# A change to a kernel

A Trainium2 kernel in raw Bass. Each change is traced through the code before it is run; then its result is given, and at the end why.

## The inputs

From the reference program:

~~~python
D_MODEL = 1024
BATCH = 1
SEQ = 512
DEPTH = 1
CHUNK = 64
D_MIX = D_MODEL
SSD_HEADS = 8
SSD_HEAD_DIM = 64
SSD_INNER = SSD_HEADS * SSD_HEAD_DIM
SSD_GROUPS = 2
SSD_STATE = 128
CONV_WIDTH = 4
SSD_CONV_DIM = SSD_INNER + 2 * SSD_GROUPS * SSD_STATE
ATT_HEADS = 8
ATT_HEAD_DIM = 64
ATT_INNER = ATT_HEADS * ATT_HEAD_DIM
Q_BLOCK = 128
N_EXPERT_GROUPS = 4
EXPERTS_PER_GROUP = 4
N_EXPERTS = N_EXPERT_GROUPS * EXPERTS_PER_GROUP
TOP_K = 2
D_FF_EXPERT = 512
DEEPNORM_ALPHA = (2.0 * DEPTH) ** 0.25
DEEPNORM_BETA = (8.0 * DEPTH) ** -0.25
LN_EPS = 1e-5
RMS_EPS = 1e-5
IN_SIZES = (SSD_INNER, SSD_CONV_DIM, SSD_HEADS, ATT_INNER, ATT_INNER, ATT_INNER, ATT_HEADS)
D_IN_PROJ = SSD_INNER + SSD_CONV_DIM + SSD_HEADS + 3 * ATT_INNER + ATT_HEADS
DEPTH_2 = 2
N_MIXERS = 2
N_ATTN_LAYERS = (DEPTH_2 + 1) // 2
N_RWKV_LAYERS = DEPTH_2 // 2
DA_HEADS = 8
DA_HEAD_DIM = D_MODEL // (2 * DA_HEADS)
DA_QBLOCK = 128
RW_HEAD = 64
RW_HEADS = D_MODEL // RW_HEAD
RW_GN_EPS = 64e-5
def setup_inputs(seed=0):
    out = dict(first_inputs(seed))
    for name, value in second_inputs(seed + 1).items():
        if name != "x":
            out[name + "_2"] = value
    return out
def setup_inputs(seed=0):
    import zlib
    import numpy as np
    out = dict(_drawn_inputs(seed))
    spreads = {}
    factors = {'conv_b': 3.993,
     'router_group_b': 5.462,
     'router_expert_b': 5.397,
     'attn_subln_g_2': 6.278,
     'rw_w1_2': 8.0,
     'rw_w2_2': 8.0,
     'rw_a0_2': 5.613,
     'rw_k_k_2': 8.0,
     'rw_k_a_2': 8.0,
     'rw_lnx_g_2': 22.646,
     'rw_lnx_b_2': 23.475,
     'moe_rg_b_2': 6.131,
     'moe_re_b_2': 6.286}
    for name, (base, spread) in spreads.items():
        noise = np.random.default_rng([zlib.crc32(name.encode()), seed]).standard_normal(out[name].shape)
        drawn = base * np.exp(spread * noise) if base else spread * noise
        out[name] = __import__('jax').numpy.asarray(drawn.astype(out[name].dtype))
    for name, factor in factors.items():
        out[name] = (out[name] * factor).astype(out[name].dtype)
    return out
~~~

## The kernel

This version passes the check below. Parts that the changes do not touch are left out, as marked.

~~~python
from contextlib import ExitStack
import numpy as np
import concourse.bass as bass
from concourse import mybir
F32 = mybir.dt.float32
I32 = mybir.dt.int32
U32 = mybir.dt.uint32
ALU = mybir.AluOpType
ACT = mybir.ActivationFunctionType
AX = mybir.AxisListType.X
P = 128
T = 512
D = 1024
NT = T // P
NK = D // P
CH = 512
# ... lines 17 to 20 left out
BLK = 32
BUF_BLOCKS = 72
SPARE_BLOCK = 69
AHEAD = 2
HEADS = 8
HD = 64
# ... lines 27 to 33 left out
SCALE = HD ** -0.5
# ... lines 35 to 43 left out
        self.sem = sem
        self.total = 0
    def take(self, n):
        base = self.total
        self.total += n
        return base
class Chain:
    def __init__(self, eng, steps):
        self.eng, self.steps = eng, steps
    def __call__(self, ins):
        self.steps.total += 1
        ins.then_inc(self.steps.sem, 1)
        self.eng.wait_ge(self.steps.sem, self.steps.total)
def build(nc, a, out, stop=None):
    ctx = ExitStack()
    with ctx:
        def sb(name, cols, dt=F32):
            return ctx.enter_context(nc.sbuf_tensor(name, [P, cols], dt))
        def signal(name):
            return Signal(ctx.enter_context(nc.semaphore(name)))
        ring = sb("ring", SLOTS * NK * CH)
        x_tok = sb("x_tok", NT * D)[:, :].rearrange("p (j d) -> p j d", j=NT)
        xt_mem = sb("xt_mem", NK * T)
        xT = xt_mem[:, :].rearrange("p (k t) -> p k t", k=NK)
        arena = sb("arena", 16448)
        rows = sb("rows", 2 * D)
        cst = sb("cst", 8 * P + BLK + 64)
# ... lines 71 to 76 stand in the diff
        ident, mask_qk, upto, before, ones, low_ts, low_st, upto_st = (const(n) for n in range(8))
        iota_f = cst[:, 8 * P:8 * P + BLK]
        cols = cst[:, 8 * P + BLK:8 * P + BLK + 64]
        eps_ln = cols[:, 0:1]
        one_col = cols[:, 1:2]
        eps_gn = cols[:, 2:3]
        def view(mem, at, *shape):
            n = int(np.prod(shape))
            v = mem[:, at:at + n]
            if len(shape) == 2:
                return v.rearrange("p (a b) -> p a b", a=shape[0])
            if len(shape) == 3:
                return v.rearrange("p (a b c) -> p a b c", a=shape[0], b=shape[1])
            return v
        def slot(n):
            return ring[:, n * NK * CH:(n + 1) * NK * CH]
        arrived = [signal(f"chunk_arrived{n}") for n in range(SLOTS)]
        arrived_x = [signal(f"third_expert_{kind}_arrived") for kind in ("first_half", "second_half", "down")]
        loaded = signal("params_loaded")
        x_loaded = signal("x_loaded")
        router_in = signal("router_loaded")
        mixer_params = signal("mixer_params_loaded")
        zeroed = signal("xybuf_zeroed")
        rows_stored = signal("gate_rows_stored")
        rows_spread = signal("gate_rows_spread")
        consts = signal("consts_ready")
        mm = signal("matmuls_done")
        tr = signal("transposes_done")
        ev = signal("act_evacuated")
        padded = signal("queries_padded")
        dve_chain = signal("dve_chain")
        act_chain = signal("act_chain")
        pool_chain = signal("pool_chain")
        scaled = signal("norm_scaled")
        ln_done = signal("norm_done")
        rows_in = [signal(f"expert_rows_gathered{j}") for j in range(NT)]
        stat = signal("variance_ready")
        sq = signal("deviation_ready")
        stored = signal("output_stored")
        pe_a = signal("pe_a_done")
        pe_b = signal("pe_b_done")
# ... lines 118 to 154 left out
                def _(pe):
                    for k in range(NK):
                        for j in range(NT):
                            ins = pe.transpose(ps[:, k, j * P:(j + 1) * P], src(j, k), ident)
                        ins.then_inc(tr.sem, 1)
                @block.scalar
                def _(act):
                    for k in range(0, NK, 2):
                        act.wait_ge(tr.sem, t0 + k + 1)
                        act.activation(dst[:, k, :], ps[:, k, :], ACT.Copy)
                @block.vector
                def _(dve):
                    for k in range(1, NK, 2):
                        dve.wait_ge(tr.sem, t0 + k + 1)
                        dve.tensor_copy(dst[:, k, :], ps[:, k, :])
# ... lines 170 to 172 left out
        mean_var = view(lnx, 0, NT, 4)
        sums = view(lnx, 16, 2, 12)
# ... lines 175 to 177 left out
        def gather_rows(pool, y1, y2, slots_i):
            for j in range(NT):
                for n, y in enumerate((y1, y2)):
                    pool.indirect_dma_start(out=y[:, j, :], out_offset=None, in_=xybuf,
                                            in_offset=bass.IndirectOffsetOnAxis(ap=slots_i[:, n, j:j + 1], axis=0))\
                        .then_inc(rows_in[j].sem, 16)
        def alpha_rows(act, alpha):
            act.preload_act_table(ACT.Sqrt)
            for j in range(NT):
                act.activation(x_tok[:, j, :], x_tok[:, j, :], ACT.Copy, scale=alpha).then_inc(act_a.sem, 1)
        def update_rows(dve, link, j, n0, y1, y2, w1, w2):
            xj, mv = x_tok[:, j, :], mean_var[:, j, :]
            dve.wait_ge(act_a.sem, n0["alpha"] + j + 1)
            dve.wait_ge(rows_in[j].sem, n0["rows"][j] + 32)
# ... lines 192 to 197 left out
            dve.wait_ge(sq.sem, n0["sq"] + j + 1)
            link(dve.reciprocal(mv[:, 3:4], mv[:, 2:3]))
            dve.tensor_scalar(mv[:, 1:2], mv[:, 0:1], mv[:, 3:4], -1.0, ALU.mult, ALU.mult).then_inc(scaled.sem, 1)
        def norm_rows(act, j, n0):
            mv = mean_var[:, j, :]
            act.wait_ge(stat.sem, n0["stat"] + j + 1)
            act.activation(mv[:, 2:3], mv[:, 1:2], ACT.Sqrt, bias=eps_ln).then_inc(sq.sem, 1)
            act.wait_ge(scaled.sem, n0["scales"] + j + 1)
            act.activation(x_tok[:, j, :], x_tok[:, j, :], ACT.Identity, bias=mv[:, 1:2], scale=mv[:, 3:4]).then_inc(ln_done.sem, 1)
        def keep_busy(pe, count):
            for _ in range(count):
                pe.matmul(ps[:, 7, :], ident, cst[:, 0:4 * P], start=True, stop=True)
# ... lines 210 to 216 left out
        def take_rows(act, j, n0):
            for c in range(2):
                act.wait_ge(tr.sem, n0["turned"] + 2 * j + c + 1)
                for k in range(4 * c, 4 * c + 4):
                    ins = act.activation(xT[:, k, j * P:(j + 1) * P], ps[:, 2 * j + c, (k % 4) * P:(k % 4 + 1) * P], ACT.Identity,
                                         scale=g_col[:, k:k + 1], bias=b_col[:, k:k + 1])
# ... lines 223 to 270 left out
                def _(sp):
                    sp.dma_start(x_tok, a["x"][0].rearrange("(j p) d -> p j d", p=P)).then_inc(x_loaded.sem, 16)
                    stream_mixer(sp, 0, 1)
                    sp.wait_ge(x_loaded.sem, l0 + 16)
# ... lines 275 to 341 left out
        EARLY_HEADS = 3
# ... lines 343 to 361 left out
        def in_proj_stage():
# ... lines 363 to 369 left out
            c0, m0, e0, z0 = consts.take(3), mm.take(len(jobs)), ev.take(len(jobs)), dve_a.take(32)
# ... lines 371 to 376 left out
            zeros = view(v_tok.rearrange("p j d -> p (j d)"), 0, D)
            for name, c in chunk_of.items():
                used[first + c] = (mm.sem, m0 + at[name, 3] + 1)
            def evicted(*job):
                return ev.sem, e0 + at[job] + 1
            with nc.Block() as block:
                @block.sync
                def _(sp):
                    sp.wait_ge(mixer_params.sem, params)
                    stream_mixer(sp, first + 1, first + SLOTS)
                    sp.wait_ge(consts.sem, c0 + 3)
                    sp.dma_start(xybuf.rearrange("(r p) d -> p r d", p=P),
                                 zeros.unsqueeze(1).to_broadcast([P, xybuf.shape[0] // P, D])).then_inc(zeroed.sem, 16)
                    stream_mixer(sp, first + SLOTS, first + 8)
                    sp.wait_ge(dve_b.sem, g0 + 1)
                    for n, of in enumerate((gate_c[0:HEADS, :], gate_c[F_ROW:F_ROW + HEADS, :])):
                        sp.dma_start(gate_rows[n, :].rearrange("(h t) -> h t", h=HEADS), of).then_inc(rows_stored.sem, 16)
                    sp.wait_ge(rows_stored.sem, st0 + 32)
                    for n in range(2):
# ... lines 396 to 399 left out
                def _(pool):
                    link = Chain(pool, pool_chain)
                    pool.memset(zeros, 0.0).then_inc(consts.sem, 1)
                    link(pool.memset(xbc[:, :, 0:CONV_W - 1], 0.0))
                    with nc.allow_non_contiguous_dma("one value per partition"):
                        pool.dma_start(coef[0:HEADS, :], a["a_log"][0].unsqueeze(1)).then_inc(loaded.sem, 16)
                        pool.dma_start(gnorm, a["ssd_norm_g"][0].rearrange("(c p) -> p c", p=P)).then_inc(loaded.sem, 16)
                        for e in range(2):
                            pool.dma_start(dskip[e * HD:(e + 1) * HD, :],
                                           a["d_skip"][0].rearrange("(c e) -> e c", e=2)[e, :].partition_broadcast(HD)).then_inc(loaded.sem, 16)
                    pool.wait_ge(mixer_params.sem, params)
                    pool.tensor_tensor(bgate, bgate, sign, ALU.mult).then_inc(consts.sem, 1)
                @block.tensor
                def _(pe):
                    pe.wait_ge(mixer_params.sem, params)
                    pe.transpose(ps[:, 7, 0:P], param_rows, ident).then_inc(tr.sem, 1)
                    for n, (name, j) in enumerate(jobs):
                        if n == 7:
                            pe.wait_ge(consts.sem, c0 + 3)
# ... lines 419 to 453 left out
                        ins.then_inc(mm.sem, 1)
                @block.scalar
                def _(act):
                    link = Chain(act, act_chain)
                    act.wait_ge(tr.sem, t0 + 1)
                    act.activation(param_cols, ps[:, 7, 0:60], ACT.Copy).then_inc(consts.sem, 1)
                    act.wait_ge(consts.sem, c0 + 3)
                    for n, (name, j) in enumerate(jobs):
                        act.wait_ge(mm.sem, m0 + n + 1)
                        bank = ps[:, n % 8, :]
                        if name == "gate":
                            act.activation(gate_u, bank[0:64, :], ACT.Identity, bias=bgate, scale=sign).then_inc(ev.sem, 1)
# ... lines 466 to 469 left out
                            link(act.activation(tmp, tmp, ACT.Exp, scale=-1.0))
                            act.activation(tmp, tmp, ACT.Ln, bias=one_col[0:64, :]).then_inc(act_a.sem, 1)
                            continue
                        if name == "z":
                            ins = act.activation(zT[:, j, :], bank, ACT.Silu, bias=zcol[:, j:j + 1])
                        elif name == "gate_turned":
                            act.activation(gate_c_tok, bank[:, 0:256].rearrange("p (j r) -> p j r", j=NT), ACT.Copy)
                            ins = act.activation(gate_u_tok, bank[:, 256:512].rearrange("p (j r) -> p j r", j=NT), ACT.Copy)
                        elif name == "xs_turned":
                            ins = act.activation(xs_tok[:, j, :], bank, ACT.Copy)
                        elif name == "v":
                            act.wait_ge(zeroed.sem, 16)
                            ins = act.activation(v_tok[:, j, :], bank, ACT.Copy)
                        elif name == "cb":
                            g, i = j // 4, j % 4
                            ins = act.activation(cb[:, g, i * P:(i + 1) * P], bank[:, 0:P], ACT.Copy)
                            if i < NT - 1:
                                ins = act.activation(cb[:, g, OFF_AT[i]:OFF_AT[i] + T - (i + 1) * P], bank[:, P:T - i * P], ACT.Copy)
                        else:
                            c = chunk_of[name]
                            dst = {"xs": xbc[:, j, 3:515], "bc": xbc[:, 4 + j, 3:515], "q": qT[:, j, :], "k": kT[:, j, :]}[name]
                            ins = act.activation(dst, bank, ACT.Identity, bias=bcol[:, 4 * (c - 1) + j:4 * (c - 1) + j + 1])
# ... lines 492 to 504 left out
                def _(dve):
# ... lines 506 to 514 left out
                    dve.wait_ge(consts.sem, c0 + 3)
# ... lines 516 to 546 left out
        def ssd_and_attention_stage():
            PAIRS = HEADS // 2
            jobs = PAIRS * NT
            DEEP = 8
            logs = [zT[:, 2 * g, :] for g in range(GROUPS)]
            c0, e0, p0 = dve_b.take(HEADS - EARLY_HEADS), act_a.take(HEADS), ln_done.take(HEADS)
# ... lines 553 to 560 left out
            m0, x0, g0 = pe_a.take(2 * jobs), dve_a.take(jobs), act_a.take(2 * jobs)
# ... lines 562 to 568 left out
            with nc.Block() as block:
                @block.sync
                def _(sp):
                    c = moe_at[0]
                    sp.wait_ge(act_a.sem, e0 + HEADS)
                    stream_mixer(sp, c, c + 1)
                    sp.wait_ge(pe_c.sem, y0 + PAIRS)
                    stream_mixer(sp, c + 2, c + 4)
                    sp.wait_ge(dve_a.sem, x0 + jobs)
                    stream_mixer(sp, c + 1, c + 2)
                @block.gpsimd
                def _(pool):
                    for n in range(jobs):
                        pool.wait_ge(recip.sem, v0 + n + 1)
                        if n >= 2:
                            pool.wait_ge(tr.sem, t0 + 2 * (n - 1))
                        for c in range(2):
                            pool.tensor_scalar(shares[n % 2][c], ident, st[:, n % DEEP, 6 + c:7 + c], None, ALU.mult)\
                                .then_inc(padded.sem, 1)
                @block.tensor
                def _(pe):
                    def sums(g):
# ... lines 591 to 593 left out
                    def scores(n):
# ... lines 595 to 599 left out
                        for lo, hi in ((j * P, (j + 1) * P), (0, j * P))[0:1 + (j > 0)]:
# ... lines 601 to 604 left out
                            for c, part in enumerate(parts):
                                of = slice(c * HD, (c + 1) * HD)
# ... lines 607 to 656 left out
                def _(act):
# ... lines 658 to 660 left out
                    def exps(n):
                        act.wait_ge(dve_a.sem, x0 + n + 1)
                        for c in range(2):
                            if n >= 3:
                                act.wait_ge(tr.sem, t0 + 2 * (n - 3) + c + 1)
                            act.activation(prob[n % 3][c][:, 0:width(n)], score(n, c), ACT.Exp, bias=st[:, n % DEEP, 2 + c:3 + c],
                                           scale=SCALE, accum_out=st[:, n % DEEP, 4 + c:5 + c]).then_inc(act_a.sem, 1)
# ... lines 668 to 739 left out
        def attention_stage(n_comp, q, k, v, dv_head, put, lam, heads_out):
# ... lines 741 to 743 left out
            DEEP = 8
            st = view(small, 696, DEEP, 8)
            m0, x0, e0 = pe_a.take(jobs * n_comp), dve_a.take(jobs * n_comp), act_a.take(jobs * n_comp)
            normed = HEADS if n_comp == 2 else 0
            t0, c0, o0, d0 = tr.take(jobs + normed), act_b.take(jobs + normed), pe_b.take(jobs), dve_c.take(normed or jobs)
# ... lines 749 to 770 left out
            with nc.Block() as block:
                if normed:
                    @block.gpsimd
                    def _(pool):
                        for h in range(HEADS):
                            pool.wait_ge(ev.sem, u0 + NT * (h + 1))
                            if h >= 2:
                                pool.wait_ge(dve_c.sem, d0 + h - 1)
                            oh = o2[:, :, h * P:(h + 1) * P]
                            pool.tensor_tensor(squares[h % 2].rearrange("p (j d) -> p j d", j=NT), oh, oh, ALU.mult).then_inc(padded.sem, 1)
# ... lines 781 to 835 left out
                def _(act):
# ... lines 837 to 848 left out
                    for s in range(STEPS):
                        if s < jobs:
                            for c in range(n_comp):
# ... lines 852 to 854 left out
                                act.activation(prob[s % 3][c][:, 0:width(s)], score(s, c), ACT.Exp,
                                               bias=st[:, s % DEEP, 2 + c:3 + c], scale=SCALE,
                                               accum_out=st[:, s % DEEP, 4 + c:5 + c]).then_inc(act_a.sem, 1)
                        n = s - 3
                        if 0 <= n < jobs:
# ... lines 860 to 863 left out
                            act.activation(turned[n % 2][:, 0:width(n)], ps[:, 4 + at % 2, 0:width(n)], ACT.Copy,
                                           scale=-1.0 if n_comp == 2 else 1.0).then_inc(act_b.sem, 1)
# ... lines 866 to 873 left out
                def _(dve):
# ... lines 875 to 894 left out
                    def scale_head(h):
                        for b, (start, end) in enumerate(batches):
                            if h == start:
                                of = cols[:, 16 + NT * start:16 + NT * end]
                                dve.wait_ge(sq.sem, q1 + b + 1)
                                link(dve.reciprocal(of, of))
                        oh = o2[:, :, h * P:(h + 1) * P]
                        dve.tensor_tensor(oh, oh, head_ms[:, h, :].unsqueeze(2).to_broadcast([P, NT, P]), ALU.mult).then_inc(scaled.sem, 1)
                    for s in range(STEPS):
# ... lines 904 to 912 left out
                        if s in squared_at:
                            head_scales(squared_at[s])
# ... lines 915 to 921 stand in the diff
            E, EPG = n_experts[l], n_experts[l] // 4
            G = 4
            NR = G + E
            MAXB = 2 * T // BLK + E
            at = [0]
            def take(*shape, dt=F32):
                v = view(arena, at[0], *shape)
                at[0] += int(np.prod(shape))
                return v.bitcast(dt) if dt != F32 else v
# ... lines 931 to 937 left out
            w1, w2, ratio = take(NT), take(NT), take(NT)
# ... lines 939 to 942 left out
            slots = take(2, NT)
            slots_i = take(2, NT, dt=U32)
            ahead_by, one_hots, one_hot = take(2, NT), take(2 * NT * BLK).rearrange("p (n j s) -> p n j s", n=2, j=NT), take(NT, BLK)
# ... lines 946 to 951 stand in the diff
            third = at[0]
            assert third + 2 * NK * CH <= 16448
# ... lines 954 to 958 left out
            def bc(v, n):
                return v.unsqueeze(2).to_broadcast([P, v.shape[1], n])
            def mid(v, n):
                return v.unsqueeze(1).to_broadcast([P, n, v.shape[1]])
            third_at = [arena[:, third:third + NK * CH], arena[:, third + NK * CH:third + 2 * NK * CH], xt_mem[:, :]]
            base = {n: steps[n].take(count) for n, count in STEP_COUNTS.items()}
            def at_step(n, count):
                return steps[n].sem, base[n] + count
            s_hot, s_gathered, s_steps, s_xg, s_gu_1, s_gu_2, s_silu_1, s_silu_2, s_h, s_hT_1, s_hT_2, s_down, s_y = (
                signal(f"{n}{l}").sem for n in (
# ... lines 969 to 971 left out
            s_stored = [signal(f"rows_stored{l}_{b}").sem for b in range(AHEAD)]
            s_gu, s_silu, s_hT = (s_gu_1, s_gu_2), (s_silu_1, s_silu_2), (s_hT_1, s_hT_2)
            c0 = moe_at[l]
            quarters = [slice(q * BLK, (q + 1) * BLK) for q in range(4)]
            W = D // 4
            HALF = P // 2
            first = moe_at[l] - 2
            m0, l0, n0 = mm.take(2 * NT), loaded.take(64), {"stat": stat.take(NT), "sq": sq.take(NT)}
            for c in range(2):
                used[first + c] = (mm.sem, m0 + 2 * NT - 1 + c)
            def value(eng, n, low=1, high=MAXB):
                return eng.value_load(table[0:1, n], min_val=low, max_val=high)
            with nc.Block() as block:
                @block.sync
                def _(sp):
                    stream_mixer(sp, first + SLOTS, first + SLOTS + 2)
                    sp.wait_ge(*at_step("logits_done", NT))
                    for kind in range(3):
                        sp.dma_start(third_at[kind], expert_src(l, 2, kind)).then_inc(arrived_x[kind].sem, 16)
                    sp.wait_ge(*at_step("placed", TABLED))
# ... lines 992 to 1006 left out
                    if l < 2:
                        for n in range(mixer_at[l + 1], mixer_at[l + 1] + 3):
                            k = (n - SLOTS - c0) // 3
                            e = 3 * (k // 2) + k % 2
                            sp.wait_ge(s_down, value(sp, slice(e + 1, e + 2)))
                            load_chunk(sp, n)
                @block.gpsimd
                def _(pool):
# ... lines 1015 to 1017 left out
                    pool.wait_ge(mm.sem, m0 + 2 * NT)
                    pool.iota(iota_g, pattern=[[1, G]], base=0, channel_multiplier=0, allow_small_or_imprecise_dtypes=True)
                    pool.iota(iota_e, pattern=[[1, E]], base=0, channel_multiplier=0, allow_small_or_imprecise_dtypes=True)
# ... lines 1021 to 1030 stand in the diff
                    def turn(j, c):
                        pe.wait_ge(*at_step("rows_added", 2 * j + c + 1))
                        for k in range(4):
                            to = (4 * c + k) * P
                            ins = pe.transpose(ps[:, 2 * j + c, k * P:(k + 1) * P], x_tok[:, j, to:to + P], ident)
                        ins.then_inc(steps["rows_turned"].sem, 1)
                    def raw_logits(j):
                        if j == 0:
                            pe.wait_ge(*at_step("router_weighted", 1))
                        for k in range(NK):
                            if k % 4 == 0:
                                pe.wait_ge(*at_step("rows_taken", 2 * j + 2))
                            ins = pe.matmul(ps[:, 2 * j, 0:R_PAD], xT[:, k, j * P:(j + 1) * P], weighted[0][:, k, :],
                                            start=(k == 0), stop=(k == NK - 1))
                        ins.then_inc(steps["logits"].sem, 1)
                    def sums():
# ... lines 1047 to 1049 left out
                        pe.matmul(ps[:, 1, R_PAD:2 * R_PAD], ones[0:1, :], brow, start=False, stop=True).then_inc(steps["column_sums"].sem, 1)
                    for j in range(NT):
                        for c in range(2):
# ... lines 1053 to 1058 left out
                            ins.then_inc(mm.sem, 1)
# ... lines 1060 to 1071 left out
                    pe.wait_ge(*at_step("picked", 1))
                    pe.matmul(ps[:, 3, 0:NT * E], ones, pick.rearrange("p j e -> p (j e)"), start=True, stop=True)\
                      .then_inc(steps["counted"].sem, 1)
                    pe.matmul(ps[:, 1, 0:NT * E], before, pick.rearrange("p j e -> p (j e)"), start=True, stop=True)\
                      .then_inc(steps["counted"].sem, 1)
                    def gather(n):
                        pe.wait_ge(s_hot, n + 1)
                        for j in range(NT):
                            for q, to in enumerate(quarters):
                                ins = pe.matmul(ps[to, 5, 0:W], one_hot[:, j, :], x_tok[:, j, q * W:(q + 1) * W],
                                                start=(j == 0), stop=(j == NT - 1))
                        ins.then_inc(s_gathered, 1)
                    def expert(i, q):
# ... lines 1085 to 1094 left out
                        start, end = value(pe, bass.ds(3 * i + q, 1), 0), value(pe, bass.ds(3 * i + q + 1, 1))
                        with pe.Fori(start, end) as g:
                            pe.wait_ge(s_xg, g + 1)
                            for half in range(2):
                                pe.wait_ge(*there[half])
                                for k in range(NK):
                                    for q, at in enumerate(quarters):
# ... lines 1102 to 1108 stand in the diff
                                pe.wait_ge(s_hT[half], g + 1)
                                for f in range(2 * half, 2 * half + 2):
                                    for q, at in enumerate(quarters):
                                        ins = pe.matmul(ps[at, 4, 0:W], hT[:, f, :], w_d[:, f, q * W:(q + 1) * W],
                                                        start=(f == 0), stop=(f == NT - 1))
                            ins.then_inc(s_down, 1)
                    keep_busy(pe, 5)
# ... lines 1116 to 1121 stand in the diff
                    for q in range(E % 3):
                        expert(E // 3, q)
                @block.scalar
                def _(act):
                    for j in range(NT):
                        act.wait_ge(stat.sem, n0["stat"] + j + 1)
                        act.activation(mean_var[:, j, 2:3], mean_var[:, j, 1:2], ACT.Sqrt, bias=eps_ln).then_inc(sq.sem, 1)
                        for c in range(2):
                            act.wait_ge(*at_step("rows_turned", 2 * j + c + 1))
                            act.activation(xT[:, 4 * c:4 * c + 4, j * P:(j + 1) * P],
                                           ps[:, 2 * j + c, :].rearrange("p (k t) -> p k t", k=4), ACT.Copy).then_inc(steps["rows_taken"].sem, 1)
                        act.wait_ge(*at_step("scales", j + 1))
                        act.activation(x_tok[:, j, :], x_tok[:, j, :], ACT.Identity, bias=mean_var[:, j, 1:2],
                                       scale=mean_var[:, j, 3:4]).then_inc(steps["normed"].sem, 1)
                    act.wait_ge(*at_step("maxima_taken", 1))
                    act.activation(expo, expo, ACT.Exp).then_inc(steps["exps"].sem, 1)
                    act.wait_ge(*at_step("maxima_taken", 2))
                    act.activation(ratio, ratio, ACT.Exp).then_inc(steps["exps"].sem, 1)
# ... lines 1140 to 1143 left out
                    act.wait_ge(*at_step("places_ready", 2))
                    for b in range(AHEAD - 1):
                        store_quarters((SPARE_BLOCK + b) * BLK, b, range(4))
                    act.wait_ge(*at_step("placed", TABLED))
                    fours = value(act, slice(E + 2, E + 3), high=MAXB // AHEAD)
# ... lines 1149 to 1164 left out
                def _(dve):
# ... lines 1166 to 1172 left out
                    def scales(j):
                        mv = mean_var[:, j, :]
                        dve.wait_ge(*at_step("rows_added", 2 * j + 2))
                        for c in range(2):
                            ins = dve.bn_stats(sums[:, j % 2, 6 * c:6 * c + 6], x_tok[:, j, c * CH:(c + 1) * CH])
                        link(ins)
                        dve.bn_aggr(mv[:, 0:2], sums[:, j % 2, :]).then_inc(stat.sem, 1)
                        dve.wait_ge(sq.sem, n0["sq"] + j + 1)
                        link(dve.reciprocal(mv[:, 3:4], mv[:, 2:3]))
                        dve.tensor_scalar(mv[:, 1:2], mv[:, 0:1], mv[:, 3:4], -1.0, ALU.mult, ALU.mult).then_inc(steps["scales"].sem, 1)
# ... lines 1183 to 1197 left out
                    def hot(n, count):
                        if n != 0:
                            dve.tensor_scalar(ahead_by, ahead_by, -float(BLK), None, ALU.add).then_inc(s_steps, 1)
                            dve.wait_ge(s_steps, count)
                        dve.tensor_tensor(one_hots.rearrange("p n j s -> p (n j) s"),
                                          bc(ahead_by.rearrange("p n j -> p (n j)"), BLK), mid(iota_f, 2 * NT), ALU.is_equal)\
                           .then_inc(s_steps, 1)
                        dve.wait_ge(s_steps, count + 1)
                        dve.tensor_tensor(one_hot, one_hots[:, 0, :, :], one_hots[:, 1, :, :], ALU.add).then_inc(s_hot, 1)
# ... lines 1207 to 1232 left out
                    dve.tensor_tensor(expo, gl, bc(gmax, G), ALU.subtract).then_inc(steps["maxima_taken"].sem, 1)
# ... lines 1234 to 1240 left out
                    dve.tensor_tensor(pick, pick1, pick2, ALU.add).then_inc(steps["picked"].sem, 1)
                    dve.tensor_tensor(ratio, m2, m1, ALU.subtract).then_inc(steps["maxima_taken"].sem, 1)
                    scale_rows(NT - 1).then_inc(steps["placed"].sem, 1)
                    of_tile = ps[:, 3, 0:NT * E].rearrange("p (j e) -> p j e", j=NT)
                    dve.wait_ge(*at_step("counted", 1))
                    link(dve.tensor_reduce(counts, of_tile.rearrange("p j e -> p e j"), AX, ALU.add))
                    link(dve.tensor_scalar(count_i, counts, float(BLK - 1), None, ALU.add))
                    link(dve.tensor_scalar(count_s, count_i, BLK.bit_length() - 1, None, ALU.arith_shift_right))
# ... lines 1249 to 1259 left out
                    dve.wait_ge(*at_step("counted", 2))
                    link(dve.tensor_tensor(ahead, ahead, ps[:, 1, 0:NT * E].rearrange("p (j e) -> p j e", j=NT), ALU.add))
# ... lines 1262 to 1269 stand in the diff
                    dve.tensor_copy(table[:, 1:E], ends[:, 0:E - 1])
                    for n in (E, E + 1):
                        dve.tensor_scalar(table[:, n:n + 1], total_i[:, 1:2], float(AHEAD), None, ALU.mult)
                    dve.tensor_copy(table[:, E + 2:E + 3], total_i[:, 1:2]).then_inc(steps["placed"].sem, 1)
                    dve.wait_ge(*at_step("exps", 2))
                    link(dve.tensor_reduce(gsum, expo, AX, ALU.add))
                    link(dve.tensor_scalar(w2, ratio, 1.0, None, ALU.add))
# ... lines 1277 to 1290 stand in the diff
                            for half in range(2):
                                dve.wait_ge(s_silu[half], g + 1)
                                dve.tensor_tensor(hidden[:, half, :], silu_g[:, half, :], ps[:, 2 + half, HALF:P], ALU.mult)\
                                   .then_inc(s_h, 1)
                                dve.wait_ge(s_h, 2 * g + 1 + half)
# ... lines 1296 to 1304 stand in the diff
            for x in arrived_x:
                x.take(16 * (E // 3))
            loaded.take(32 if last else 64)
            return w1, w2, slots_i
        def after_experts(n):
            first = mixer_at[n]
# ... lines 1311 to 1317 stand in the diff
                    for j in range(NT):
                        sp.wait_ge(dve_b.sem, d0 + j + 1)
                        sp.dma_start(out[0, j * P:(j + 1) * P, :], x_tok[:, j, :]).then_inc(stored.sem, 16)
                    sp.wait_ge(stored.sem, o0 + 16 * NT)
# ... lines 1322 to 1341 stand in the diff
        q2 = view(arena, 0, DA_HEADS, T)
        k2 = view(arena, NK * T, DA_HEADS, T)
        v2 = view(arena, 2 * NK * T, NT, D)
        o2 = view(arena, 3 * NK * T, NT, D)
        lam = cols[:, 8:9]
        lam_rows = rows[:, 0:256].rearrange("p (n d) -> p n d", n=4)
        subln = cols[:, 10:11]
        def norm_qkv_stage(alpha, w1, w2, slots_i):
            first, y1, y2 = after_experts(1)
            jobs = [(c, j) for j in range(NT) for c in range(2)] + [(c, j) for c in range(2, 6) for j in range(4)]
            n0, l0, lam0, d0 = tail_bases(), loaded.total, loaded.take(32), dve_b.take(1)
            m0, e0 = mm.take(24), ev.take(24)
            for c in range(6):
                used[first + c] = (mm.sem, m0 + max(n for n, job in enumerate(jobs) if job[0] == c) + 1)
# ... lines 1356 to 1358 left out
            with nc.Block() as block:
                @block.sync
                def _(sp):
                    sp.wait_ge(rows_in[0].sem, n0["rows"][0] + 32)
                    load_chunk(sp, first + 3)
                    sp.wait_ge(stat.sem, n0["stat"] + NT)
                    for n in range(first + 4, first + SLOTS):
                        load_chunk(sp, n)
                    stream_mixer(sp, first + SLOTS, first + 12)
                @block.gpsimd
                def _(pool):
                    gather_rows(pool, y1, y2, slots_i)
                    pool.wait_ge(dve_b.sem, d0 + 1)
                    pool.dma_start(lam_rows, a["attn_lambda_2"][0].partition_broadcast(P)).then_inc(loaded.sem, 16)
                    with nc.allow_non_contiguous_dma("one value per partition"):
                        pool.dma_start(subln, a["attn_subln_g_2"][0].unsqueeze(1)).then_inc(loaded.sem, 16)
# ... lines 1375 to 1436 left out
        def norm_rkv_stage(alpha, w1, w2, slots_i):
            first, y1, y2 = after_experts(2)
# ... lines 1439 to 1452 left out
            m0, e0, p0, r0 = mm.take(28), ev.take(28), mixer_params.take(16 * 8), lora_in.take(16 * 3)
            x0, c0 = dve_a.take(NT + 5), consts.take(3)
            for c in range(6):
                used[first + c] = (mm.sem, m0 + (7, 8, 16, 20, 24, 28)[c])
            with nc.Block() as block:
# ... lines 1458 to 1467 left out
                    sp.wait_ge(rows_in[0].sem, n0["rows"][0] + 32)
                    for dst, src in ((lora_w, a["rw_w1_2"][0]), (lora_a, a["rw_a1_2"][0]), (lora_g, a["rw_g1_2"][0])):
                        sp.dma_start(dst, src.rearrange("(k p) n -> p k n", p=P)).then_inc(lora_in.sem, 16)
                    sp.wait_ge(stat.sem, n0["stat"] + NT)
# ... lines 1472 to 1481 left out
                def _(pool):
                    link = Chain(pool, pool_chain)
                    pool.memset(param_rows, 0.0).then_inc(consts.sem, 1)
                    gather_rows(pool, y1, y2, slots_i)
                    link(pool.memset(same_head, 0.0))
                    pool.memset(same_head[0:HD, 0:HD], 1.0)
                    pool.memset(same_head[HD:P, HD:P], 1.0).then_inc(consts.sem, 1)
                @block.vector
                def _(dve):
# ... lines 1491 to 1497 left out
                    def mix_tile(j):
                        of = slice(j * P, (j + 1) * P)
# ... lines 1500 to 1617 left out
        def wkv_stage():
# ... lines 1619 to 1621 left out
            H = RC
# ... lines 1623 to 1682 left out
                def _(sp):
                    def load(dst, src):
                        sp.dma_start(dst, src).then_inc(mixer_params.sem, 16)
                    load(ln_g, a["rw_lnx_g_2"][0].partition_broadcast(P))
                    load(ln_b, a["rw_lnx_b_2"][0].partition_broadcast(P))
                    load(g2a, a["rw_g2_2"][0][0:P])
                    sp.wait_ge(E["lora"], NK)
                    load(g2b[0:GATE_LORA - P, :], a["rw_g2_2"][0][P:GATE_LORA])
                    sp.wait_ge(E["mnc"], NK)
                    stream_mixer(sp, mixer_at[2] + 8, mixer_at[2] + 9)
                    sp.wait_ge(mixer_params.sem, g0 + 16 * G2_LOADS)
# ... lines 1694 to 2004 left out
                        dve.tensor_tensor(norm, kk, kk, ALU.mult).then_inc(E["sq"], 1)
# ... lines 2006 to 2161 left out
                def _(sp):
                    c = mixer_at[2] + 8
                    stream_mixer(sp, c + 2, c + 3)
                    sp.wait_ge(padded.sem, n0 + 2)
                    sp.wait_ge(dve_c.sem, f0 + 1)
                    stream_mixer(sp, c + 1, c + 2)
                    stream_mixer(sp, c + 3, c + 4)
                @block.gpsimd
                def _(pool):
                    link = Chain(pool, pool_chain)
                    values_added(pool, link, LAST, y_added_2).then_inc(padded.sem, 1)
                    link(values_added(pool, link, LAST - 1, y_added))
                    pool.wait_ge(dve_a.sem, x0 + 3)
                    scaled_rows(pool, link, LAST - 1, y_vars[(LAST - 1) % 2])
                    pool.tensor_tensor(rT[:, LAST - 1, :], rT[:, LAST - 1, :], y_added, ALU.add).then_inc(padded.sem, 1)
# ... lines 2177 to 2193 left out
                def _(act):
                    act.wait_ge(dve_a.sem, x0 + 1)
                    act.activation(y_squares, rT[:, LAST, :], ACT.Square).then_inc(act_a.sem, 1)
                    act.wait_ge(dve_a.sem, x0 + 2)
                    act.activation(small[:, 728:744], small[:, 728:744], ACT.Sqrt, bias=eps_gn, scale=1.0 / HD).then_inc(act_a.sem, 1)
                    for c in range(NK):
                        act.wait_ge(tr.sem, t0 + c + 1)
                        act.activation(mT[:, c, :], ps[:, 4 + c % 4, :], ACT.Copy).then_inc(ev.sem, 1)
# ... lines 2202 to 2227 left out
                def _(sp):
                    sp.dma_start(out[0].rearrange("(j p) d -> p j d", p=P), x_tok).then_inc(stored.sem, 16)
                    sp.wait_ge(stored.sem, o0 + 16)
# ... lines 2231 to 2270 left out
    E = gate.shape[0]
# ... lines 2272 to 2296 left out
~~~

## The check

Each version is built for the chip and then run in the instruction-level simulator with its race detector on. The run must end, and the outputs must be finite and agree with the reference within bounds. A version can fail by a data race, a semaphore race, a deadlock, NaN or inf, wrong values, a read of memory that it has not written, or a refusal by the build. The simulator fills memory that was never written with NaN and refuses most reads of bytes that still belong to an earlier tile.

## Change 1, to the kernel above

~~~diff
--- before.py
+++ after.py
@@ -71,6 +71,7 @@
         small = sb("small", 760)
         ps = ctx.enter_context(nc.psum_tensor("ps", [P, 8, 512], F32))
         xybuf = nc.dram_tensor("xybuf", [BUF_BLOCKS * BLK, D], F32).ap()
+        xbuf = nc.dram_tensor("xbuf", [BUF_BLOCKS * BLK, D], F32).ap()
         gate_rows = nc.dram_tensor("gate_rows", [2, HEADS * T], F32).ap()
         def const(n, w=P):
             return cst[:, n * P:n * P + w]
@@ -915,7 +916,8 @@
                         if s in scaled_at:
                             scale_head(scaled_at[s])
         STEP_COUNTS = {"router_weighted": 1, "rows_added": 2 * NT, "rows_turned": 2 * NT, "rows_taken": 2 * NT, "scales": NT, "normed": NT, "column_sums": 1, "logits": NT, "logits_done": NT,
-                       "places_ready": 2, "maxima_taken": 2, "picked": 1, "exps": 2, "counted": 2, "placed": 2}
+                       "places_ready": 2, "maxima_taken": 2, "picked": 1, "exps": 2, "counted": 2, "placed": 2,
+                       "slotted": 1, "inputs_sent": 2 * NT * 16}
         LAST_TILE_SCALED, TABLED = 1, 2
         steps = {n: signal(f"layer_{n}") for n in STEP_COUNTS}
         def project_and_experts(l, alpha, mT, g_src, b_src, g_src_2, b_src_2, last=False):
@@ -946,6 +948,10 @@
             xg = take(NK, BLK)
             silu_g, hidden, hT = take(2, P // 2), take(2, P // 2), take(4, BLK)
             y_sb = take(AHEAD, D // 4)
+            sent = l == 0
+            if sent:
+                x_in = take(AHEAD, D // 4)
+                s_loaded = [signal(f"inputs_loaded_{b}").sem for b in range(AHEAD)]
             total_i = take(2, dt=I32)
             odd, late, after = take(1), take(E), take(E)
             pad_at = 3 * E // 4
@@ -1021,10 +1027,33 @@
                     pool.memset(table, 0)
                     pool.memset(ahead[:, 0:1, :], 0.0).then_inc(steps["places_ready"].sem, 1)
                     pool.memset(y_sb, 0.0).then_inc(steps["places_ready"].sem, 1)
+                    def load_inputs(start, b):
+                        for q, to in enumerate(quarters):
+                            pool.dma_start(x_in[to, b, :], xbuf[bass.ds(start, BLK), q * W:(q + 1) * W]).then_inc(s_loaded[b], 16)
+                    if sent:
+                        load_inputs(SPARE_BLOCK * BLK, 1)
                     pool.wait_ge(*at_step("placed", LAST_TILE_SCALED))
+                    if sent:
+                        pool.wait_ge(*at_step("slotted", 1))
+                        for j in range(NT):
+                            for n in range(2):
+                                pool.indirect_dma_start(out=xbuf, out_offset=bass.IndirectOffsetOnAxis(ap=slots_i[:, n, j:j + 1], axis=0),
+                                                        in_=x_tok[:, j, :], in_offset=None).then_inc(steps["inputs_sent"].sem, 16)
                     load_norm_rows(pool, g_src_2, b_src_2)
                     if not last:
                         load_norm_cols(pool, g_src_2, b_src_2)
+                    if sent:
+                        pool.wait_ge(*at_step("placed", TABLED))
+                        fours = value(pool, slice(E + 2, E + 3), high=MAXB // AHEAD)
+                        pool.wait_ge(*at_step("inputs_sent", 2 * NT * 16))
+                        load_inputs(3 * BLK, 0)
+                        with pool.Fori(0, fours) as p:
+                            for b in range(AHEAD):
+                                g = AHEAD * p + b
+                                pool.wait_ge(s_xg, g + 2)
+                                load_inputs((g + 4) * BLK, (b + 1) % AHEAD)
+                        for b in range(AHEAD):
+                            pool.wait_ge(s_loaded[b], fours * 64 + 64)
                 @block.tensor
                 def _(pe):
                     NR_, wr, brow = router_at(l)
@@ -1102,7 +1131,8 @@
                                         ins = pe.matmul(ps[at, 2 + half, 0:P], xg[:, k, :], w_gu[half][:, k, q, :],
                                                         start=(k == 0), stop=(k == NK - 1))
                                 ins.then_inc(s_gu[half], 1)
-                            gather(g + 1)
+                            if not sent:
+                                gather(g + 1)
                             pe.wait_ge(*there[2])
                             pe.wait_ge(s_y, g + 1)
                             for half in range(2):
@@ -1116,6 +1146,9 @@
                     pe.wait_ge(*at_step("placed", LAST_TILE_SCALED))
                     gather(0)
                     pe.wait_ge(*at_step("placed", TABLED))
+                    if sent:
+                        pe.wait_ge(s_xg, 1)
+                        gather(1)
                     with pe.Fori(0, E // 3) as i:
                         for q in range(3):
                             expert(i, q)
@@ -1262,8 +1295,8 @@
                     link(dve.scalar_tensor_tensor(pos, mid(starts, NT), float(BLK), ahead, ALU.mult, ALU.add))
                     link(dve.tensor_tensor(at_slot, picks, pos.unsqueeze(1).to_broadcast([P, 2, NT, E]), ALU.mult))
                     link(dve.tensor_reduce(slots, at_slot, AX, ALU.add))
-                    dve.tensor_copy(ahead_by, slots)
-                    link(dve.tensor_scalar(slots_i, slots, float(BLK), None, ALU.add))
+                    dve.tensor_scalar(slots_i, slots, float(BLK), None, ALU.add).then_inc(steps["slotted"].sem, 1)
+                    link(dve.tensor_copy(ahead_by, slots))
                     hot(0, 0)
                     link(dve.tensor_scalar(total_i[:, 0:1], ends[:, E - 1:E], float(AHEAD - 1), None, ALU.add))
                     link(dve.tensor_scalar(total_i[:, 1:2], total_i[:, 0:1], AHEAD.bit_length() - 1, None, ALU.arith_shift_right))
@@ -1277,14 +1310,18 @@
                     link(dve.tensor_tensor(w1, gsum, w2, ALU.mult))
                     link(dve.reciprocal(w1, w1))
                     dve.tensor_tensor(w2, w1, ratio, ALU.mult)
-                    def take_inputs():
-                        dve.transpose(xg.rearrange("p k s -> p (k s)"), ps[:, 5, 0:W]).then_inc(s_xg, 1)
+                    def take_inputs(of=ps[:, 5, 0:W]):
+                        dve.transpose(xg.rearrange("p k s -> p (k s)"), of).then_inc(s_xg, 1)
                     dve.wait_ge(*at_step("placed", TABLED))
                     fours = value(dve, slice(E + 2, E + 3), high=MAXB // AHEAD)
                     dve.memset(spot, 0.0).then_inc(s_y, 1)
                     dve.wait_ge(s_gathered, 1)
                     take_inputs()
                     hot(1, 2)
+                    if sent:
+                        dve.wait_ge(s_loaded[1], 64)
+                        dve.wait_ge(s_gathered, 2)
+                        link(dve.tensor_copy(x_in[:, 1, :], ps[:, 5, 0:W]))
                     with dve.Fori(0, fours) as p:
                         for b in range(AHEAD):
                             g = AHEAD * p + b
@@ -1296,9 +1333,14 @@
                                 dve.transpose(hT[:, 2 * half:2 * half + 2, :].rearrange("p f s -> p (f s)"), hidden[:, half, :])\
                                    .then_inc(s_hT[half], 1)
                             dve.wait_ge(s_gu[1], g + 1)
-                            dve.wait_ge(s_gathered, g + 2)
-                            take_inputs()
-                            hot(2, 2 * g + 4)
+                            if sent:
+                                after_b = (b + 1) % AHEAD
+                                dve.wait_ge(s_loaded[after_b], p * 64 + 64)
+                                take_inputs(x_in[:, after_b, :])
+                            else:
+                                dve.wait_ge(s_gathered, g + 2)
+                                take_inputs()
+                                hot(2, 2 * g + 4)
                             dve.wait_ge(s_down, g + 1)
                             dve.wait_ge(s_stored[b], p * 64 + 64)
                             dve.tensor_copy(y_sb[:, b, :], ps[:, 4, 0:W]).then_inc(s_y, 1)
@@ -1311,7 +1353,9 @@
             return first, view(slot((first + 4) % SLOTS), 0, NT, D), view(slot((first + 5) % SLOTS), 0, NT, D)
         def last_norm_stage(alpha, w1, w2, slots_i):
             y1, y2 = view(arena, NK * T, NT, D), view(arena, 2 * NK * T, NT, D)
+            alphas, weights_of = view(xt_mem, 0, P), view(xt_mem, P, NT, 2, P)
             n0, l0, d0, o0 = tail_bases(), loaded.total, dve_b.take(NT), stored.take(16 * NT)
+            c0, m0 = consts.take(1), mm.take(NT)
             with nc.Block() as block:
                 @block.sync
                 def _(sp):
@@ -1322,20 +1366,51 @@
                 @block.gpsimd
                 def _(pool):
                     gather_rows(pool, y1, y2, slots_i)
+                @block.tensor
+                def _(pe):
+                    keep_busy(pe, 5)
+                    pe.wait_ge(consts.sem, c0 + 1)
+                    for j in range(NT):
+                        pe.wait_ge(rows_in[j].sem, n0["rows"][j] + 32)
+                        for c in range(2):
+                            half = slice(c * CH, (c + 1) * CH)
+                            pe.matmul(ps[:, 2 * j + c, :], alphas, x_tok[:, j, half], start=True, stop=False)
+                            pe.matmul(ps[:, 2 * j + c, :], weights_of[:, j, 0, :], y1[:, j, half], start=False, stop=False)
+                            ins = pe.matmul(ps[:, 2 * j + c, :], weights_of[:, j, 1, :], y2[:, j, half], start=False, stop=True)
+                        ins.then_inc(mm.sem, 1)
                 @block.scalar
                 def _(act):
-                    alpha_rows(act, alpha)
+                    act.preload_act_table(ACT.Sqrt)
                     for j in range(NT):
-                        norm_rows(act, j, n0)
+                        mv = mean_var[:, j, :]
+                        act.wait_ge(stat.sem, n0["stat"] + j + 1)
+                        act.activation(mv[:, 2:3], mv[:, 1:2], ACT.Sqrt, bias=eps_ln).then_inc(sq.sem, 1)
+                        act.wait_ge(scaled.sem, n0["scales"] + j + 1)
+                        act.activation(x_tok[:, j, :].rearrange("p (c d) -> p c d", c=2), ps[:, 2 * j:2 * j + 2, :], ACT.Identity,
+                                       bias=mv[:, 1:2], scale=mv[:, 3:4]).then_inc(ln_done.sem, 1)
                 @block.vector
                 def _(dve):
                     link = Chain(dve, dve_chain)
+                    def scales(j):
+                        mv = mean_var[:, j, :]
+                        dve.wait_ge(mm.sem, m0 + j + 1)
+                        for c in range(2):
+                            ins = dve.bn_stats(sums[:, j % 2, 6 * c:6 * c + 6], ps[:, 2 * j + c, :])
+                        link(ins)
+                        dve.bn_aggr(mv[:, 0:2], sums[:, j % 2, :]).then_inc(stat.sem, 1)
+                        dve.wait_ge(sq.sem, n0["sq"] + j + 1)
+                        link(dve.reciprocal(mv[:, 3:4], mv[:, 2:3]))
+                        dve.tensor_scalar(mv[:, 1:2], mv[:, 0:1], mv[:, 3:4], -1.0, ALU.mult, ALU.mult).then_inc(scaled.sem, 1)
                     def finish(j):
                         dve.wait_ge(ln_done.sem, n0["normed"] + j + 1)
                         gain_rows(dve, link, j).then_inc(dve_b.sem, 1)
+                    for j in range(NT):
+                        for n, w in enumerate((w1, w2)):
+                            dve.tensor_scalar(weights_of[:, j, n, :], ident, w[:, j:j + 1], None, ALU.mult)
+                    dve.tensor_scalar(alphas, ident, alpha, None, ALU.mult).then_inc(consts.sem, 1)
                     dve.wait_ge(loaded.sem, l0)
                     for j in range(NT):
-                        update_rows(dve, link, j, n0, y1, y2, w1, w2)
+                        scales(j)
                         if j > 0:
                             finish(j - 1)
                     finish(NT - 1)
~~~

### Trace

1. The diff, hunk by hunk.
 - DRAM `xbuf`, 72*32 = 2304 rows of 1024, is declared.
 - `STEP_COUNTS` gains `slotted` (1) and `inputs_sent` (2*4*16 = 128).
 - For `l == 0`, `x_in` (2 x 256 columns of `arena`) and two `s_loaded` semaphores.
 - Pool: a spare load, eight row scatters, then a `Fori` of block loads.
 - PE: `gather(g + 1)` leaves the expert loop when `sent`; `gather(1)` is issued before it.
 - DVE: `slots_i` is written before `ahead_by`.
 - DVE: a copy from bank 5 into `x_in[:, 1, :]`, and `take_inputs` from `x_in` in the loop.
 - `last_norm_stage`: sums move to PE through `alphas` and `weights_of` in `xt_mem` and banks 0-7; ACT and DVE read PSUM.

2. Order of `slots_i`. DVE writes it with `.then_inc(steps["slotted"].sem, 1)`. Pool waits `at_step("slotted", 1)` before using it as offsets. `ahead_by` is then written under `link`, and `hot(0, 0)` reads it after. `slots` was itself linked. Closed. For `l > 0` DVE still increments `slotted` once, which matches the count taken.

3. Do the scatters read finished `x_tok` rows? `scale_rows(NT - 1).then_inc(steps["placed"].sem, 1)` precedes the slot arithmetic on DVE, and Pool waits for `placed` 1 as well as `slotted`. Eight DMAs of 16 give 128, and Pool waits for exactly 128 before `load_inputs(3 * BLK, 0)`. The layer 0 base is the start of the semaphore, so the count is right. Both slots of a token are different rows, and within one DMA the rows are distinct.

4. Loop counts by hand. Block n lives in rows `(n+1)*32`, because `slots_i` adds BLK. Blocks 0 and 1 are gathered on PE. Block 2 is rows 96-127, loaded to `x_in[0]` (`s_loaded[0]` = 64).
 - g=0: DVE reads `x_in[1]` (block 1) after 64, and raises `s_xg` to 2. Pool, waiting for `s_xg >= 2`, loads rows 128 (block 3) into `x_in[1]`, giving 128.
 - g=1: DVE reads `x_in[0]` at 64, `s_xg` becomes 3, and Pool loads rows 160 (block 4) into `x_in[0]`.
 - g=2, p=1: DVE waits for `s_loaded[1] >= 128`, which is block 3. Correct.
 - Last: each semaphore reaches `64*fours + 64`, which is what Pool drains.
 Only one load set per semaphore is in flight, because the next waits on the `s_xg` that follows the full earlier count. MAXB = 32+16 = 48, so the highest g is 47 and the last row read is 51*32+31 = 1663, inside 2304.

5. Prologue. PE `gather(1)` waits for `s_xg` 1, so bank 5 has been read, and for `s_hot` 2 from `hot(1, 2)`. `hot(1, 2)` follows DVE's wait for `s_gathered` 1, so `one_hot` is free. `s_steps` goes 1, then 2, then 3, matching count 2 and count+1. DVE waits for `s_loaded[1] >= 64` and `s_gathered >= 2`, then copies bank 5 over `x_in[1]` under `link`. PE does not need DVE past `s_hot` 2 for this. No cycle is found. The hidden left-out lines of `expert` are not needed for it.

6. Layout. The quarter load puts columns `q*W:(q+1)*W` of 32 rows on partitions 32q..32q+31, the same placement as `ps[to, 5, 0:W]`. The transpose operand is [128, 256] F32 in SBUF, legal for Vector. `x_in` costs 2 KiB per partition inside the existing arena; the total before `third` cannot be formed because takes are left out.

7. Who writes `xbuf` before it is read? The zero fill in `in_proj_stage` is `sp.dma_start(xybuf.rearrange(...), zeros...)`: it names `xybuf` only. The only printed writers of `xbuf` are the eight scatters, to the rows in `slots_i`. The first read is `load_inputs(SPARE_BLOCK * BLK, 1)`, rows 69*32 = 2208 to 2239, issued before any scatter. Slots stay below (48+1)*32 = 1568, so no scatter ever writes these rows. That read therefore takes bytes that nothing has written, on every schedule. Its only purpose is to bring `s_loaded[1]` to 64; the data is overwritten later by the bank 5 copy.

8. Does the same hold for useful blocks? Counts per expert are rounded up to 32: `count + 31`, shifted right by 5. The rows past an expert's count in its last block get no scatter. The gather path filled them with zeros, since its one-hot column was empty. From `xbuf` they are unwritten, so NaN under the simulator's fill. With 1024 assignments over 16 experts some block from 2 on is almost surely partial, and the prefetch also reads up to blocks past the end (for g at the last trip, `(g+4)*BLK`). If nothing refused those reads, the NaN would enter `xg`, the gate and up matmuls, silu, `hT` and the stored pad rows. It would stay in its own slot's row through the matmuls, and `gather_rows` reads only assigned slots, so the final output might remain finite; the reads are still of unwritten memory.

9. `last_norm_stage`. DVE writes eight `weights_of` blocks and then `alphas` with the `consts` increment; PE waits for `c0 + 1`. 128 + 1024 columns fit `xt_mem` (4096). PE waits for `rows_in[j]` +32 before `y1`, `y2`. Each bank has one group with `start=True` first. `keep_busy` writes bank 7 earlier on PE's own queue, and matmuls complete in program order by the Trainium skill's TensorE page. DVE reads banks 2j, 2j+1 after `mm`; ACT reads them after `scaled`, which follows the reads; DVE has moved to other banks. ACT overwrites `x_tok[:, j]` only after PE's `mm` for j. The unused `act_a` counts affect no later stage. The sum equals alpha*x + w1*y1 + w2*y2. Nothing is found.

10. Weighing. The handshake, counts and last stage close. The certain fault is that `xbuf` is never initialised: the spare load reads rows 2208-2239 with no writer, earliest and on every schedule, and the padding rows follow. If the simulator only noticed the value later, it would be met as NaN on the way. The forecast is a read of never-written memory.

Verdict before the run: it reads memory that it has not written, or goes out of bounds (chance of passing: 10 in 100).

### Result

The version produced NaN or inf.

~~~text
NonfiniteError: xbuf has 8192 nan elements, 100%
~~~

## Trying a fix

Steps 7 and 8 of the trace found this. The 8192 elements are one quarter load, BLK * W = 32 * 256, and 100% NaN fits rows 2208-2239 of `xbuf`, which nothing writes. A zero fill of all 2304 rows also covers the padding rows of later blocks.

~~~diff
--- before.py
+++ after.py
@@ -99,4 +99,5 @@
         mixer_params = signal("mixer_params_loaded")
         zeroed = signal("xybuf_zeroed")
+        zeroed_in = signal("xbuf_zeroed")
         rows_stored = signal("gate_rows_stored")
         rows_spread = signal("gate_rows_spread")
@@ -389,4 +390,6 @@
                     sp.dma_start(xybuf.rearrange("(r p) d -> p r d", p=P),
                                  zeros.unsqueeze(1).to_broadcast([P, xybuf.shape[0] // P, D])).then_inc(zeroed.sem, 16)
+                    sp.dma_start(xbuf.rearrange("(r p) d -> p r d", p=P),
+                                 zeros.unsqueeze(1).to_broadcast([P, xbuf.shape[0] // P, D])).then_inc(zeroed_in.sem, 16)
                     stream_mixer(sp, first + SLOTS, first + 8)
                     sp.wait_ge(dve_b.sem, g0 + 1)
@@ -481,4 +484,5 @@
                         elif name == "v":
                             act.wait_ge(zeroed.sem, 16)
+                            act.wait_ge(zeroed_in.sem, 16)
                             ins = act.activation(v_tok[:, j, :], bank, ACT.Copy)
                         elif name == "cb":
~~~

Every row of `xbuf` is zero before ACT overwrites the zeros in `v_tok`, and so before the later expert stage scatters or loads. The fill has its own semaphore, so no wait on `zeroed` changes its count. The remaining risk is what the first fault hid: the unsynchronised scatters beside the spare load, the Pool loop and the new last stage. The handshakes recounted in steps 4 and 5 hold, so passing is likely. Chance of passing: 80 in 100.

The patched version passed the check.

The run confirms the zero fill in the simulator; the patched version was not run on a chip. The patch removes the fault that the check reports: the spare and padding rows hold defined zeros. What those rows hold is overwritten or never gathered, so by the printed code the outputs are the same with or without the fill. It satisfies the check and mends no output. It gives up no part of the change, but adds a second full fill and semaphore, and ACT's `v` copies now wait for both fills. The message names no instruction, but the spare load is Pool's first load from `xbuf`, and its rows have no writer. The "unsynchronised scatters" named before the run were no risk beside the spare load: they write rows below 1568, it reads rows 2208 to 2239, and Pool waits for all of them before its next load.

## Why change 1 failed

The message reports NaN in the elements of `xbuf`, and the simulator fills never-written memory with NaN. To pass the check, a DRAM buffer therefore needs a writer for each row that a block load reads.

Before the change the one-hot gather on PE protected these lines: it built each block from `x_tok`, and an empty one-hot column gave zeros without any read of DRAM.

By the printed code a chip's outputs would not be harmed, if the left-out silu and store lines also keep each slot in its own row. The spare load is overwritten from bank 5, each slot stays in its own row through the matmuls, and `gather_rows` reads only assigned slots. This was not run on a chip.

The trace in hindsight. The forecast was right in kind; the checker worded the fault as NaN in `xbuf`, the alternative step 10 allowed for. Step 7 decided it, by asking who writes `xbuf` under that name before the spare load, and it holds. The NaN path of step 8 was not reached in the failing run. The patched version keeps the padding reads, now over zeros. Its pass also supports, in the simulator only, the handshake of steps 4 and 5 and the last stage of step 9. Step 6's space total, step 5's "The hidden left-out lines of `expert` are not needed for it" and step 9's remark on `act_a` rested on left-out lines; that pass settles all three for the build and simulator.

To carry over. When a new DRAM buffer replaces an on-chip gather, check that every row a block load can touch, spare and padding rows included, is written under that buffer's name before the first load. If the fill borrows its source from another tile, check that the extra DMA is also waited for before that tile's reuse, by a higher count or by a semaphore of its own.
